# A change to a kernel

A Trainium2 kernel in Tile. Each change is traced through the code before it is run; then its result is given, and at the end why.

## The inputs

From the reference program:

~~~python
D_MODEL = 1024
BATCH = 1
SEQ = 512
DEPTH = 4
CHUNK = 64
N_MIXERS = 3
EPS = 1e-6
POOL_WINDOWS = (2, 4, 8, 16)
N_POOL_GROUPS = len(POOL_WINDOWS)
POOL_GROUP = D_MODEL // N_POOL_GROUPS
SB_HEAD_DIM = 64
SB_HEADS = D_MODEL // SB_HEAD_DIM
Q_BLOCK = 128
S5_GROUP = 16
S5_GROUPS = D_MODEL // S5_GROUP
S5_STATE = 64
S5_DT_MIN = 1e-3
S5_DT_MAX = 1e-1
MEM_LEN = 256
XA_HEADS = 4
XA_HEAD_DIM = D_MODEL // XA_HEADS
D_FF = ((8 * D_MODEL // 3 + 127) // 128) * 128
CONV_WIDTH = 3
N_POOL_LAYERS = (DEPTH + 2) // 3
N_SB_LAYERS = (DEPTH + 1) // 3
N_S5_LAYERS = DEPTH // 3
DEPTH_2 = 2
D_MIX = D_MODEL
N_GROUPS = 4
GROUP_WIDTH = D_MIX // N_GROUPS
HEAD_DIM = 64
GROUP_HEADS = GROUP_WIDTH // HEAD_DIM
MLA_Q_LORA = D_MODEL // 4
MLA_KV_LORA = D_MODEL // 8
MLA_NOPE = HEAD_DIM
MLA_ROPE = HEAD_DIM // 2
MLA_V = HEAD_DIM
ROPE_BASE = 10000.0
DIFF_QK = HEAD_DIM // 2
IDX_HEADS = 8
IDX_DIM = 32
TOPK_MAX = 256
NUM_BUCKETS = 32
MAX_DISTANCE = 128
NORM_EPS = 1e-6
NEG = -1e30
def setup_inputs(seed=0):
    out = dict(first_inputs(seed))
    for name, value in second_inputs(seed + 1).items():
        if name != "x":
            out[name + "_2"] = value
    return out
def setup_inputs(seed=0):
    import zlib
    import numpy as np
    out = dict(_drawn_inputs(seed))
    spreads = {}
    factors = {'s5_a_re': 8.0,
     's5_a_im': 2.996,
     's5_log_dt': 3.078,
     's5_b_re': 3.983,
     's5_b_im': 4.035,
     's5_c_re': 4.004,
     's5_c_im': 4.049,
     'xa_norm_g': 8.0,
     'mem_norm_g': 7.109,
     'ffn_conv_b': 3.369,
     'mla_qa_g_2': 8.0,
     'mla_kva_g_2': 8.0,
     'diff_lambda_2': 4.036,
     'diff_subln_g_2': 3.488}
    for name, (base, spread) in spreads.items():
        noise = np.random.default_rng([zlib.crc32(name.encode()), seed]).standard_normal(out[name].shape)
        drawn = base * np.exp(spread * noise) if base else spread * noise
        out[name] = __import__('jax').numpy.asarray(drawn.astype(out[name].dtype))
    for name, factor in factors.items():
        out[name] = (out[name] * factor).astype(out[name].dtype)
    return out
~~~

## The kernel

This version passes the check below. Parts that the changes do not touch are left out, as marked.

~~~python
import math
from contextlib import ExitStack
import concourse.bass as bass
import concourse.tile as tile
from concourse import mybir
F32 = mybir.dt.float32
F32R = mybir.dt.float32r
BF16 = mybir.dt.bfloat16
I32 = mybir.dt.int32
AF = mybir.ActivationFunctionType
ALU = mybir.AluOpType
PSUM = bass.MemoryType.PSUM
DRAM = bass.MemoryType.DRAM
D, S, MEM, DEPTH, DFF = 1024, 512, 256, 4, 2816
# ... lines 15 to 17 left out
NB = S // 128
FB = DFF // 128
# ... lines 20 to 23 left out
for _l in range(DEPTH):
    for _n in ("mixg", "xag", "memg", "ffng"):
        _vec(f"{_n}{_l}", 8)
    for _k in range(3):
        _vec(f"cw{_l}_{_k}", 2 * FB)
    _vec(f"cb{_l}", 2 * FB)
# ... lines 30 to 40 left out
_SPL = (("a_cq", 256), ("a_ckv", 128), ("a_krope", 32), ("a_gate", 256), ("b_q", 256), ("b_k", 256), ("b_v", 256),
        ("b_gate", 256), ("c_q", 256), ("c_k", 256), ("c_v", 256), ("c_qidx", 256), ("c_kidx", 32), ("c_widx", 8),
# ... lines 43 to 51 left out
WINI = {n: i for i, n in enumerate(WIN)}
# ... lines 53 to 67 left out
class Ker:
    def __init__(self, ctx, tc, I, out, dbg=None, upto=99):
        self.ctx, self.tc, self.nc, self.I, self.out, self.dbg, self.upto = ctx, tc, tc.nc, I, out, dbg, upto
# ... lines 71 to 73 left out
        self.wp = P("w")
        self.ap_ = P("act")
# ... lines 76 to 79 left out
        self.ident = self.cp.tile([128, 128], F32, name="ident")
# ... lines 81 to 87 left out
        nc.sync.dma_start(self.ident, I["ident"])
        nc.vector.memset(self.ones[:, 0:1], 1.0 / 1024)
        nc.vector.memset(self.ones[:, 1:2], 1.0 / 256)
        nc.vector.memset(self.ones[:, 2:3], 1.0 / 128)
        nc.vector.memset(self.ones[:, 3:4], 1.0)
    def v(self, name, i):
        o, n = VEC[name]
        assert i < n
        return self.vec[:, o + i:o + i + 1]
# ... lines 97 to 103 stand in the diff
        return self.psp.tile(list(shape), F32, tag="po", name=name, bufs=1)
    def zps(self, shape=(128, 512), name="z"):
        return self.psp.tile(list(shape), F32, tag="z", name=name, bufs=2)
    def trps(self, shape=(128, 512), name="tr"):
        return self.psp.tile(list(shape), F32, tag="tr", name=name, bufs=2)
    nload, share = 0, 0
    def split(self, hi, lo, src, g=None, pool=False):
        nc = self.nc
        if g is None:
            nc.scalar.activation(hi, src, AF.Copy)
            (nc.gpsimd if pool else nc.vector).tensor_sub(lo, src, hi.bitcast(F32))
        else:
# ... lines 116 to 122 stand in the diff
        w = n // len(aps)
        for i, a in enumerate(aps):
            self.nc.sync.dma_start(raw[:, i * w:(i + 1) * w], a)
        self.nload += 1
        self.split(hi[:, :n], lo[:, :n], raw[:, :n], pool=self.share and self.nload % self.share == 0)
        return hi, lo
    def mm3(self, ps, w, x, first, last):
# ... lines 130 to 133 left out
    def lin(self, ps, wname, m, xs, k0=0, last=True):
        W = self.I[wname]
        n = len(xs)
        for p in range(0, n, 8):
            c = min(8, n - p)
            hi, lo = self.wload(W[m][:, (k0 + p) * 128:(k0 + p + c) * 128], c * 128)
            for i in range(c):
                s = slice(i * 128, (i + 1) * 128)
# ... lines 142 to 144 left out
    def sumsq(self, blocks, fast=False):
        nc = self.nc
        s = None
        for i, b in enumerate(blocks):
# ... lines 149 to 158 left out
    def rsq(self, sq, col, n=S, ncol=1):
        nc = self.nc
        nb = n // 128
        ps = self.trps([128, nb], name="rps")
        for b in range(nb):
            for i, t in enumerate(sq):
# ... lines 165 to 171 left out
    def bcast(self, rt, n=S, tag="rb"):
        nc = self.nc
        ps = self.trps([128, n], name="rbps")
        for b in range(n // 128):
            nc.tensor.transpose(ps[:, b * 128:(b + 1) * 128], rt[:, b:b + 1].to_broadcast([128, 128]), self.ident)
        rb = self.T((128, n), tag=tag, name=tag, bufs=2 if tag == "rb" else 1)
        nc.scalar.activation(rb, ps, AF.Copy)
# ... lines 179 to 181 left out
    def splits(self, blocks, gname):
        out = []
        for k, b in enumerate(blocks):
            x = self.A(name="xs")
            self.split(x[:, 0, :], x[:, 1, :], b, self.v(gname, k))
            out.append(x)
# ... lines 188 to 193 left out
    def dump(self, name, blocks=None):
        if self.dbg is not None and name in self.dbg:
            for k, b in enumerate(blocks or self.h):
                self.nc.sync.dma_start(self.dbg[name][:, k, :], b)
    pool_w = {}
    def pool_raw(self, j, g):
        raw = self.T((128, 512), name="pw")
        self.nc.sync.dma_start(raw, self.I["pool_w"][j * 2 + g // 2][:, (g % 2) * 512:(g % 2 + 1) * 512])
        self.pool_w[j, g] = raw
    def pool_mixer(self, l, j, kv):
        nc = self.nc
        with self.tc.tile_pool(name=f"pool{l}", bufs=1) as mp:
            pss = []
            def products(g):
# ... lines 208 to 210 left out
                for k in range(2):
                    x = self.A(name="px")
                    self.split(x[:, 0, :], x[:, 1, :], self.h[2 * g + k], self.v(f"mixg{l}", 2 * g + k))
                    xs.append(x)
                w = mp.tile([128, 2, 512], F32R, tag="pw", name="pw", bufs=2)
                self.split(w[:, 0, :], w[:, 1, :], self.pool_w[j, g])
                for m in range(2):
                    ps = (self.pops if (g, m) == (1, 1) else self.acc if (g, m) in ((1, 0), (2, 0)) else self.zps)(
                        name="plps")
                    for k in range(2):
                        c = slice((m * 2 + k) * 128, (m * 2 + k + 1) * 128)
                        self.mm3(ps, (w[:, 0, c], w[:, 1, c]), (xs[k][:, 0, :], xs[k][:, 1, :]), k == 0, k == 1)
                    pss.append(ps)
# ... lines 224 to 231 left out
            for g in range(4):
                for m in range(2):
                    kb = 2 * g + m
# ... lines 235 to 237 left out
                    nc.vector.scalar_tensor_tensor(hn[:, 16:], pss[kb], self.v(f"poolsc{j}", kb), rb, op0=ALU.mult,
                                                   op1=ALU.mult)
                    nc.gpsimd.tensor_sub(self.h[kb], self.h[kb], hn[:, 16:])
                    cur, w_ = hn, 1
                    while w_ < win:
# ... lines 243 to 249 left out
                    nc.vector.scalar_tensor_tensor(self.h[kb], cur[:, 16:], 1.0 / win, self.h[kb], op0=ALU.mult,
# ... lines 251 to 254 left out
    def tok_major(self, xs, wname, i0, ncols, ntok, put):
        nb = ntok // 128
        for q in range(ncols // 256):
            pss = [self.acc([128, 2, 256], name="vps") for _ in range((nb + 1) // 2)]
            for kp in range(2):
                hi, lo = self.wload(self.I[wname][i0 + 2 * q + kp], 1024)
                for k in range(4):
                    kk = kp * 4 + k
                    c = slice(k * 256, (k + 1) * 256)
                    for b in range(nb):
                        t = slice(b * 128, (b + 1) * 128)
# ... lines 266 to 269 left out
            yield
# ... lines 271 to 287 left out
    def mem_kv(self, l, kvp):
        nc = self.nc
        K = lambda name, shape: self.T(shape, tag="kvt", name=name, bufs=2)
        kt = kvp.tile([128, KB, 2, MEM], F32R, tag="kt", name="kt")
        vt = kvp.tile([128, 2, 2, D], F32R, tag="vt", name="vt")
        def work():
            ms = []
            for k in range(KB):
                mt = self.T((128, MEM), name="mt") if l == 0 else K("mt", (128, MEM))
                nc.sync.dma_start(mt, self.I["mem"][:, k, :])
                if k % 2 == 0:
                    x = self.A((128, 2, 2, MEM), name="mx")
                self.split(x[:, k % 2, 0, :], x[:, k % 2, 1, :], mt, self.v(f"memg{l}", k))
                ms.append(x[:, k % 2])
            yield
            for mp in range(KB // 2):
                ps = self.acc([128, 2, MEM], name="kps")
                for i in range(2):
                    hi, lo = self.wload(self.I["xa_wk"][l * 8 + 2 * mp + i], 1024)
                    for k in range(KB):
                        s = slice(k * 128, (k + 1) * 128)
# ... lines 309 to 314 left out
                self.split(kt[:, 2 * mp:2 * mp + 2, 0, :], kt[:, 2 * mp:2 * mp + 2, 1, :], t)
                yield
            def put(ps, b, c0, n):
                t = K("vf", (128, n))
                nc.scalar.activation(t, ps, AF.Copy, scale=self.rtm[:, b:b + 1])
                self.split(vt[:, b, 0, c0:c0 + n], vt[:, b, 1, c0:c0 + n], t)
            yield from self.tok_major(ms, "xa_wv", l * 8, D, MEM, put)
        return kt, vt, work()
    def cross_attention(self, l, kt, vt):
# ... lines 324 to 327 left out
        with self.tc.tile_pool(name=f"xa{l}", bufs=1) as mp:
            def queries(hd):
                qs = []
                pss = []
                for i in range(2):
                    pss.append(self.acc(name="qps"))
                    self.lin(pss[i], "xa_wq", l * 8 + hd * 2 + i, xs)
                for ps in pss:
                    t = self.T(name="qf")
                    nc.vector.tensor_mul(t, ps, nr.rb)
                    q = self.A(name="q")
                    self.split(q[:, 0, :], q[:, 1, :], t)
                    qs.append(q)
                return qs
            def attend(hd, qs):
                probs = []
                for bp in range(2):
                    z = self.zps([128, 2, MEM], name="xz")
                    for i in range(2):
                        b = 2 * bp + i
                        t = slice(b * 128, (b + 1) * 128)
# ... lines 349 to 353 left out
                    nc.vector.tensor_reduce(sm[:, 0:2], z, axis=mybir.AxisListType.X, op=ALU.max)
                    nc.vector.tensor_scalar_mul(sm[:, 2:4], sm[:, 0:2], -1.0 / 16)
                    p = mp.tile([128, 2, MEM], F32, tag="p", name="p", bufs=4)
                    for i in range(2):
                        nc.scalar.activation(p[:, i, :], z[:, i, :], AF.Exp, scale=1.0 / 16, bias=sm[:, 2 + i:3 + i],
                                             accum_out=sm[:, 4 + i:5 + i])
                    nc.vector.reciprocal(sm[:, 6:8], sm[:, 4:6])
                    for i in range(2):
                        nc.vector.tensor_scalar_mul(p[:, i, :], p[:, i, :], sm[:, 6 + i:7 + i])
                    probs.append(p)
                pts = []
                for mb in range(2):
                    tr = self.trps(name="ptp")
                    for b in range(NB):
                        nc.tensor.transpose(tr[:, b * 128:(b + 1) * 128],
                                            probs[b // 2][:, b % 2, mb * 128:(mb + 1) * 128], self.ident)
                    pt = mp.tile([128, 2, S], F32R, tag="pt", name="pt", bufs=2)
                    self.split(pt[:, 0, :], pt[:, 1, :], tr)
                    pts.append(pt)
                for d in range(2):
                    ps = self.pops(name="ops")
# ... lines 375 to 378 left out
                    o = self.A(name="o")
                    self.split(o[:, 0, :], o[:, 1, :], ps)
                    os_.append(o)
            q = [queries(0), queries(1)]
            attend(0, q[0])
            q.append(queries(2))
            attend(1, q[1])
            q.append(queries(3))
# ... lines 387 to 389 left out
    def project(self, xs, wname, m0, k0=0, late=0):
        n = len(xs) - late
        pss = []
        for m in range(5 if late else 0):
            ps = (self.acc if m < 3 else self.zps)(name="wps")
            self.lin(ps, wname, m0 + m, xs[:n], k0, last=False)
            pss.append(ps)
        W = self.I[wname]
        g = 8 // late if late else 1
        for m in range(KB):
            if m < len(pss):
# ... lines 401 to 405 left out
                for i in range(late):
                    c = slice((m % g * late + i) * 128, (m % g * late + i + 1) * 128)
# ... lines 408 to 412 left out
    def ffn(self, l):
# ... lines 414 to 417 left out
        def up(i):
            cs = []
            for part in range(2):
                m = part * FB + i
                ps = self.acc(name="ups")
                self.lin(ps, "ffn_w_up", l * 2 * FB + m, xs)
                u = self.T((128, 2 + S), name="u")
                nc.gpsimd.memset(u[:, 0:2], 0.0)
                nc.vector.tensor_mul(u[:, 2:], ps, nr.rb)
                c = self.T(name="c")
                nc.scalar.activation(c, u[:, 2:], AF.Identity, scale=self.v(f"cw{l}_2", m), bias=self.v(f"cb{l}", m))
                nc.vector.scalar_tensor_tensor(c, u[:, 1:1 + S], self.v(f"cw{l}_1", m), c, op0=ALU.mult, op1=ALU.add)
                nc.vector.scalar_tensor_tensor(c, u[:, 0:S], self.v(f"cw{l}_0", m), c, op0=ALU.mult, op1=ALU.add)
                cs.append(c)
            nc.scalar.activation(cs[1], cs[1], AF.Silu)
            p = self.T(name="p")
            nc.gpsimd.tensor_mul(p, cs[0], cs[1])
            x = self.A(name="hid")
            self.split(x[:, 0, :], x[:, 1, :], p)
            self.tick(ticks)
            return x
        def down(hid, k0):
            self.project(hid, "ffn_w_down", l * 8, k0)
        a = [up(i) for i in range(0, 8)]
        b = [up(i) for i in range(8, 12)]
        down(a, 0)
        b += [up(i) for i in range(12, 16)]
# ... lines 445 to 448 left out
    def sb_attention(self, l, kvwork):
# ... lines 450 to 452 left out
        with self.tc.tile_pool(name="sb", bufs=1) as mp:
            one = self.ones[:, 3:4]
            vts = [self.A((128, D), F32, name="v") for _ in range(NB)]
            def put(ps, b, c0, n):
                nc.scalar.activation(vts[b][:, c0:c0 + n], ps, AF.Copy, scale=nr.rt[:, b:b + 1])
# ... lines 458 to 460 left out
            def queries(pr):
                qk = []
                for part in range(2):
                    ps = self.acc(name="qkps")
                    self.lin(ps, "sb_wqk", part * 8 + pr, xs)
                    t = mp.tile([128, S], F32, tag="qk", name="qk", bufs=4)
                    nc.vector.tensor_mul(t, ps, nr.rb)
                    qk.append(t)
                return qk
            def attend(pr, qk):
                q, k = qk
                po = self.pops()
                rows = [slice(0, 64), slice(64, 128)]
                for qb in range(NB):
                    n = 128 * (qb + 1)
                    zs = [self.zps([128, n], name="sz") for _ in range(2)]
                    for z, r in zip(zs, rows):
                        nc.tensor.matmul(z, q[r, qb * 128:n], k[r, :n], start=True, stop=False)
                    for z in zs:
                        nc.tensor.matmul(z[:, n - 128:], self.identb, self.sbmask, start=False, stop=True)
                    ats = []
                    for z in zs:
                        beta = self.T((128, n), name="beta")
                        om = self.T((128, n), name="om")
                        nc.scalar.activation(beta, z, AF.Sigmoid, scale=0.125)
                        nc.scalar.activation(om, z, AF.Sigmoid, scale=-0.125)
                        pc = mp.tile([128, S + 1], F32, tag="pc", name="pc", bufs=2)
# ... lines 488 to 491 left out
                        tr = self.trps([128, n], name="atp")
                        for kb in range(qb + 1):
                            c = slice(kb * 128, (kb + 1) * 128)
                            nc.tensor.transpose(tr[:, c], beta[:, c], self.ident)
                        at = self.T((128, n), name="at")
                        nc.vector.tensor_copy(at, tr)
                        ats.append(at)
                    for kb in range(qb + 1):
                        c = slice(kb * 128, (kb + 1) * 128)
                        for hd in range(2):
                            head = pr * 2 + hd
                            nc.tensor.matmul(po[rows[hd], qb * 128:n], vts[kb][:, head * 64:head * 64 + 64],
                                             ats[hd][:, c], start=kb == 0, stop=kb == qb)
                if pr % 2 == 0:
                    of.append(self.A((128, 2, S), F32, name="of"))
                nc.scalar.activation(of[-1][:, pr % 2, :], po, AF.Copy)
            def parts(pr):
                o = self.A(name="o")
                self.split(o[:, 0, :], o[:, 1, :], of[pr // 2][:, pr % 2, :])
                os_.append(o)
# ... lines 512 to 514 left out
            for pr in range(8):
                nxt = queries(pr + 1) if pr < 7 else None
                next(kvwork, 0)
                next(kvwork, 0)
                if pr == 6:
                    for p in range(6):
                        parts(p)
                attend(pr, qk)
                qk = nxt
                if pr > 5:
                    parts(pr)
# ... lines 526 to 534 left out
    def s5_params(self):
# ... lines 536 to 545 left out
        with self.tc.tile_pool(name="s5p", bufs=1) as mp:
            X = {}
            for n in ("a_re", "a_im", "dt"):
                X[n] = mp.tile([128, 32], F32, name="s5" + n)
                nc.sync.dma_start(X[n], self.I["s5_" + n])
# ... lines 551 to 573 left out
            _, dt = expm1(X["dt"], 32)
            zr = mp.tile([128, 32], F32, name="zr")
            zi = mp.tile([128, 32], F32, name="zi")
            V.tensor_mul(zr, X["a_re"], dt)
            V.tensor_mul(zi, X["a_im"], dt)
# ... lines 579 to 582 left out
            for i, m in enumerate(mult):
# ... lines 584 to 586 left out
            yield
# ... lines 588 to 590 left out
            yield
# ... lines 592 to 626 left out
            pr = mp.tile([128, 9, 32], F32, name="pr")
# ... lines 628 to 688 left out
    def s5_outs(self):
        nc = self.nc
        V = nc.vector
        with self.tc.tile_pool(name="s5q", bufs=1) as mp:
            pall = mp.tile([128, 640], F32, name="pall")
            nc.sync.dma_start(pall, self.psc)
            pr = pall[:, 0:288].rearrange("p (a b) -> p a b", b=32)
# ... lines 696 to 777 left out
        for pc in range(4):
# ... lines 779 to 802 left out
    def s5_mixer(self, l, kvwork):
# ... lines 804 to 807 left out
        with self.s5ctx:
# ... lines 809 to 841 left out
            def states(pc, ms):
# ... lines 843 to 868 left out
                X = self.A((128, 2, 8, 64), F32, name="X")
                nc.gpsimd.memset(X[:, :, :, 0:1], 0.0)
                up, dn = slice(0, 64), slice(64, 128)
# ... lines 872 to 875 left out
                nc.gpsimd.tensor_sub(X[up, 0, :, 1:], t1[up], t2[up])
                nc.gpsimd.tensor_sub(X[up, 1, :, 1:], t1[dn], t2[dn])
# ... lines 878 to 881 left out
                V.tensor_add(X[dn, 0, :, 1:], t1[up], t2[up])
                V.tensor_add(X[dn, 1, :, 1:], t1[dn], t2[dn])
                return X
            def outputs(pc, X, ts):
                yp = [self.trps([128, 8, 64], name="yp") for _ in range(2)]
                for hf in range(2):
                    T8, o = ts[hf]
                    for g in range(8):
                        y = yp[g % 2][:, hf * 4 + g // 2, :]
                        nc.tensor.matmul(y, T8[:, g, :], Us[pc][:, hf * 8 + g, :], start=True, stop=False)
                        nc.tensor.matmul(y, o[:, g, :], X[:, g % 2, hf * 4 + g // 2, :], start=False, stop=True)
                for g2 in range(2):
                    ys = self.T((128, 8, 64), name="ys")
                    nc.scalar.activation(ys, yp[g2], AF.Gelu_apprx_tanh)
# ... lines 896 to 898 left out
            X = states(0, ms)
            next(kvwork, 0)
            for pc in range(4):
# ... lines 902 to 905 left out
                outputs(pc, X, ts)
                next(kvwork, 0) if pc == 0 else None
                X = nxt
# ... lines 909 to 914 left out
            for k in range(KB):
                y = self.T((128, 8, 64), name="y5")
                nc.sync.dma_start(y, ysc[k * 128:(k + 1) * 128])
                x = self.A(name="yx")
                pm = lambda a: a.rearrange("p (c j) -> p c j", j=8)
                src = y.rearrange("p j c -> p c j")
                nc.scalar.activation(pm(x[:, 0, :]), src, AF.Copy)
                V.tensor_sub(pm(x[:, 1, :]), src, pm(x[:, 0, :]).bitcast(F32))
                xs.append(x)
            for m in range(KB):
# ... lines 925 to 928 left out
                pv = self.acc(name="pv")
                self.lin(pv, "s5_w_glu", m, xs)
                V.tensor_mul(sg, sg, pv)
                nc.gpsimd.tensor_add(self.h[m], self.h[m], sg)
    def bias_tiles(self, bp):
# ... lines 934 to 939 left out
        for dst, c0, n in ((rs, 0, 512), (rs1, 512, 128)):
            oh = self.T((32, n), name="oh")
            nc.sync.dma_start(oh, self.I["onehot"][:, c0:c0 + n])
            ps = self.zps([12, n], name="rps")
# ... lines 944 to 948 left out
        yield
        for hh in range(12):
            t = self.T(name="tz")
            nc.sync.dma_start(t, bass.AP(tensor=rsc.tensor, offset=rsc.offset + hh * 640, ap=[[1, 128], [1, 512]]))
            ps = self.zps(name="fps")
            nc.tensor.matmul(ps, flip, t, start=True, stop=True)
            b = self.T(name="bz")
            nc.scalar.activation(b, ps, AF.Copy)
            nc.gpsimd.memset(b[0:64, 448:512], NEG)
            nc.sync.dma_start(self.bsc[hh], b)
            yield
    def bias(self, hh):
        t = self.b2p.tile([128, 512], F32, tag="bias", name="bias", bufs=3)
        self.nc.sync.dma_start(t, self.bsc[hh])
        return t
    def consts2(self, bp):
# ... lines 965 to 968 left out
        nc.sync.dma_start(mk, self.I["cmask"])
        self.cmask = bp.tile([128, 128], BF16, name="cmaskb")
        nc.vector.tensor_copy(self.cmask, mk)
# ... lines 972 to 975 left out
        pr = self.T((128, 2, 2, 32), name="lpr")
        nc.vector.tensor_mul(pr, lt[:, :, 0::2, :], lt[:, :, 1::2, :])
        sm = self.T((128, 2, 2), tag="r8", name="lsm", bufs=2)
        nc.vector.tensor_reduce(sm, pr, axis=mybir.AxisListType.X, op=ALU.add)
        nc.scalar.activation(sm, sm, AF.Exp)
# ... lines 981 to 985 left out
    def pv(self, po, qb, p, v, n):
        nc = self.nc
        tr = self.trps([128, n], name="atp")
        for kb in range(qb + 1):
            c = slice(kb * 128, (kb + 1) * 128)
            nc.tensor.transpose(tr[:, c], p[:, c], self.ident)
        at = self.T((128, n), name="at")
        nc.scalar.activation(at, tr, AF.Copy)
        for kb in range(qb + 1):
            nc.tensor.matmul(po, at[:, kb * 128:(kb + 1) * 128], v(kb), start=kb == 0, stop=kb == qb)
    def biased_exp(self, z, bias, nmax, total, n):
        nc = self.nc
        e = self.T((128, n), name="be")
        nc.vector.tensor_tensor_reduce(e, z, bias, -1.0, 3e38, op0=ALU.add, op1=ALU.min, accum_out=nmax)
        nc.scalar.activation(e, e, AF.Exp, scale=-1.0, bias=nmax, accum_out=total)
        return e
    def normalized(self, po, total):
        rec = self.T((128, 8), tag="rec", name="rec", bufs=2)
        self.nc.vector.reciprocal(rec, total)
        o = self.T((128, NB, 2, 64), name="ot")
        self.nc.vector.tensor_mul(o.rearrange("p b h d -> p h b d"), po,
                                  rec.rearrange("p (h b) -> p h b", b=NB)[:, :, :, None].to_broadcast([128, 2, NB, 64]))
        return o
    def gated(self, st, gname, i, o, g=None):
        nc = self.nc
        tr = self.trps(name="rtr")
        for b in range(NB):
            nc.tensor.transpose(tr[:, b * 128:(b + 1) * 128], o[:, b].rearrange("p h d -> p (h d)"), self.ident)
        p = self.T(name="yp")
        nc.vector.scalar_tensor_tensor(p, tr, 0.5 if g is None else g, st["gate", gname][:, i, :], op0=ALU.mult,
                                       op1=ALU.mult)
        y = self.A(name="y")
        self.split(y[:, 0, :], y[:, 1, :], p)
        st["y", gname, i] = y
    def stack(self, parts, order):
        nc = self.nc
        t = self.b2p.tile([96, 4, 512], F32R, tag="stk", name="stk", bufs=2)
        for s, part in enumerate(order):
            nc.sync.dma_start(t[32 * s:32 * s + 32].bitcast(F32),
                              parts[:, part, :].rearrange("(g p) n -> p g n", g=4))
        return t
    def diff_attn(self, j, st, vbc, pr):
        nc = self.nc
        dq, dk = self.stack(st["dq"][pr], (0, 1, 0)), self.stack(st["dk"][pr], (0, 0, 1))
        if True:
            po = self.pops((128, 2, NB, 64))
            ss = self.T((128, 8, 4), tag="ss", name="ss", bufs=2)
            for hl in range(2):
                head = pr * 2 + hl
                bias = [self.bias(head * 2 + m) for m in range(2)]
                for qb in range(NB):
                    n = 128 * (qb + 1)
                    i = hl * NB + qb
                    es = []
                    for m in range(2):
                        z = self.zps([128, n], name="dz")
                        nc.tensor.matmul(z, dq[:, hl * 2 + m, qb * 128:n], dk[:, hl * 2 + m, :n], start=True, stop=True)
                        es.append(self.biased_exp(z, bias[m][:, 512 - n:], ss[:, i, 2 + m:3 + m], ss[:, i, m:m + 1], n))
                    c = self.T((128, 2), tag="sm", name="dsm", bufs=6)
                    nc.vector.reciprocal(c[:, 0:1], ss[:, i, 1:2])
                    nc.vector.scalar_tensor_tensor(c[:, 1:2], ss[:, i, 0:1], self.lam[:, j:j + 1], c[:, 0:1],
                                                   op0=ALU.mult, op1=ALU.mult)
                    nc.vector.scalar_tensor_tensor(es[0], es[1], c[:, 1:2], es[0], op0=ALU.mult, op1=ALU.add)
                    self.pv(po[:, hl, qb, :], qb, es[0], lambda kb: vbc[:, kb, head * 64:head * 64 + 64], n)
                    yield
            o = self.normalized(po, ss[:, :, 0])
# ... lines 1052 to 1054 left out
            nc.vector.tensor_reduce(r, sq, axis=mybir.AxisListType.X, op=ALU.add)
            nc.vector.tensor_scalar(r, r, 1.0 / 64, EPS, op0=ALU.mult, op1=ALU.add)
            nc.gpsimd.tensor_tensor(r, r, self.mhalf[:, :8], op=ALU.pow)
            nc.vector.tensor_scalar_mul(r, r, 0.5 * (1.0 - (0.8 - 0.6 * math.exp(-0.3 * j))))
            of = o.rearrange("p b h d -> p (b h) d")
            nc.vector.tensor_mul(of, of, r[:, :, None].to_broadcast([128, 8, 64]))
            while ("gate", "b") not in st:
                yield
            self.gated(st, "b", pr, o, self.v(f"subg{j}", 0))
            yield
    def mla(self, j, st, pr):
        nc = self.nc
        va = st["va"]
        if True:
            po = self.pops((128, 2, NB, 64))
            ss = self.T((128, 8, 4), tag="ss", name="ss", bufs=2)
            for hl in range(2):
                head = pr * 2 + hl
                q, k = st["qh"][pr][:, hl, :], st["kh"][pr][:, hl, :]
                for qb in range(NB):
                    n = 128 * (qb + 1)
                    i = hl * NB + qb
                    z = self.zps([128, n], name="mz")
                    nc.tensor.matmul(z, q[:, qb * 128:n], k[:, :n], start=True, stop=False)
                    nc.tensor.matmul(z[:, n - 128:], self.identb, self.cmask, start=False, stop=True)
                    nc.vector.tensor_reduce(ss[:, i, 1:2], z, axis=mybir.AxisListType.X, op=ALU.max)
                    nc.vector.tensor_scalar_mul(ss[:, i, 2:3], ss[:, i, 1:2], -1.0)
                    e = self.T((128, n), name="me")
                    nc.scalar.activation(e, z, AF.Exp, bias=ss[:, i, 2:3], accum_out=ss[:, i, 0:1])
                    self.pv(po[:, hl, qb, :], qb, e, lambda kb: va[:, kb, head * 64:head * 64 + 64], n)
                    yield
            o = self.normalized(po, ss[:, :, 0])
            while ("gate", "a") not in st:
                yield
            self.gated(st, "a", pr, o)
            yield
    def dsa_select(self, j, iq, ks, wt, sel):
        nc = self.nc
        ixs = {}
        for qb in range(1, NB):
            n = 128 * (qb + 1)
            ix = ixs[qb] = self.b2p.tile([128, n], F32, tag=f"ix{qb}", name="ix", bufs=1)
            nc.gpsimd.memset(ix, 0.0)
            nc.gpsimd.memset(ix[0:64, n - 64:n], NEG)
            for hh in range(8):
                z = self.zps([128, n], name="iz")
                nc.tensor.matmul(z, iq[hh // 4][:, hh % 4, qb * 128:n], ks[:, :n], start=True, stop=True)
                t = self.T((128, n), name="ir")
                w = wt[:, qb * 8 + hh:qb * 8 + hh + 1]
# ... lines 1104 to 1109 left out
                if hh % 2:
                    yield
        for qb in range(1, NB):
            ix = ixs[qb]
            for r in range(16):
                m8 = self.T((128, 8), tag="m8", name="m8", bufs=2)
                nc.vector.max(m8, ix)
                nc.vector.match_replace(ix, m8, ix, -3e38)
                yield
            nc.vector.tensor_scalar(sel[qb], ix, -2e38, NEG, op0=ALU.is_gt, op1=ALU.mult)
            yield
    def dsa(self, j, st, vbc, sel):
        nc = self.nc
        cq, ck = st["cq"], st["ck"]
        for pr in range(2):
            po = self.pops((128, 2, NB, 64))
            ss = self.T((128, 8, 4), tag="ss", name="ss", bufs=2)
            bts = [self.bias(8 + pr * 2 + hl) for hl in range(2)]
            for qb in range(NB):
                n = 128 * (qb + 1)
                zs = [self.zps([128, n], name="cz") for _ in range(2)]
                for hl in range(2):
                    rows = slice(hl * 64, hl * 64 + 64)
                    nc.tensor.matmul(zs[hl], cq[rows, pr, qb * 128:n], ck[rows, pr, :n], start=True, stop=True)
                for hl in range(2):
                    head = pr * 2 + hl
                    i = hl * NB + qb
                    bias = bts[hl][:, 512 - n:]
                    if qb:
                        bs = self.T((128, n), name="bs")
                        nc.gpsimd.tensor_add(bs, bias, sel[qb])
                        bias = bs
                    e = self.biased_exp(zs[hl], bias, ss[:, i, 2:3], ss[:, i, 0:1], n)
                    self.pv(po[:, hl, qb, :], qb, e, lambda kb: vbc[:, kb, 256 + head * 64:256 + head * 64 + 64], n)
                    yield
            o = self.normalized(po, ss[:, :, 0])
            while ("gate", "c") not in st:
                yield
            self.gated(st, "c", pr, o)
            yield
    def second(self, bp):
        nc = self.nc
        V = nc.vector
        self.tick(99)
        gg = bp.tile([128, 8], F32, name="gg")
        o1, _ = VEC["fin"]
        o2, _ = VEC["ng0"]
        V.tensor_mul(gg, self.vec[:, o1:o1 + 8], self.vec[:, o2:o2 + 8])
        for j in range(2):
            xs = []
            if j == 0:
                for k in range(KB):
                    x = self.A(name="xs")
                    self.split(x[:, 0, :], x[:, 1, :], self.h[k], gg[:, k:k + 1])
                    xs.append(x)
                sq = None
                sq2 = self.T(name="sq2")
                for k in range(KB):
# ... lines 1168 to 1170 left out
                    nc.scalar.activation(t2, self.h[k], AF.Square, scale=self.v("fin", k))
# ... lines 1172 to 1177 left out
                ps = self.trps([128, NB], name="rps")
                for b in range(NB):
# ... lines 1180 to 1202 left out
    def mixer2(self, j, xs, nr, bp):
        nc = self.nc
        V = nc.vector
        F = lambda name, shape=(128, 2, 512): bp.tile(list(shape), F32, tag="f", name=name, bufs=3)
        E = lambda name: self.T((128, 512), tag="kvt", name=name, bufs=2)
        st = {}
# ... lines 1209 to 1216 left out
        def raw(name):
# ... lines 1218 to 1220 left out
        def blk(name, dst, scale=None, ns=3, na=0):
            ps = raw(name)
            if scale is None:
                V.tensor_mul(dst, ps, nr.rb)
            else:
                V.scalar_tensor_tensor(dst, ps, scale, nr.rb, op0=ALU.mult, op1=ALU.mult)
            pump(ns, na)
            return dst
        def gate(gname, ns, na):
            gt = self.A((128, 2, 512), F32, name="gate")
            for i in range(2):
                g = blk(f"{gname}_gate{i}", E("g"), None, 0, 0)
                nc.scalar.activation(gt[:, i, :], g, AF.Tanh, scale=0.5)
                V.scalar_tensor_tensor(gt[:, i, :], gt[:, i, :], 1.0, g, op0=ALU.add, op1=ALU.mult)
                if i:
                    st["gate", gname] = gt
                pump(ns, na)
        def parts(name, scale=None):
            t = blk(name, E("bt"), scale)
            x = self.A(name="bx")
            self.split(x[:, 0, :], x[:, 1, :], t)
# ... lines 1242 to 1247 left out
        KX = blk("KX", E("KX"))
        ks = bp.tile([96, 512], F32R, tag="ks", name="ks")
        for i in range(3):
            nc.scalar.activation(ks[32 * i:32 * i + 32], KX[0:32], AF.Copy)
        V.tensor_sub(ks[64:96], KX[0:32], ks[0:32].bitcast(F32))
        iq = [self.stack(parts(f"c_qidx{i}"), (0, 1, 0)) for i in range(2)]
        wp = self.trps([128, 32], name="wtp")
        for b in range(NB):
            nc.tensor.transpose(wp[:, 8 * b:8 * b + 8], KX[96:104, b * 128:(b + 1) * 128], self.ident[96:104, 96:104])
        wt = bp.tile([128, 32], F32, tag="wt", name="wt")
        V.tensor_copy(wt, wp)
        sel = {qb: bp.tile([128, 128 * (qb + 1)], BF16, tag=f"sel{qb}", name="sel") for qb in range(1, NB)}
        select = self.dsa_select(j, iq, ks, wt, sel)
        kh = st["kh"] = [self.A((128, 2, 512), F32, name="kh") for _ in range(2)]
# ... lines 1262 to 1264 left out
        for m in range(2):
            for r in (64, 96):
                nc.gpsimd.tensor_add(kh[m][r:r + 32], k1[64:96, None, :].to_broadcast([32, 2, 512]),
                                     k2[64:96, None, :].to_broadcast([32, 2, 512]))
        cqs, sqs = [], []
        for i in range(2):
            t = blk(f"a_cq{i}", E("cq"))
            sq = self.T(name="sq", tag="sq", bufs=2)
            nc.scalar.activation(sq, t, AF.Square)
            sqs.append(sq)
            x = self.A(name="cqx")
            self.split(x[:, 0, :], x[:, 1, :], t, self.v(f"qag{j}", i))
            cqs.append(x)
# ... lines 1278 to 1280 left out
        t = blk("a_ckv0", E("ckv"))
        sq = self.T(name="sq", tag="sq", bufs=2)
        nc.scalar.activation(sq, t, AF.Square)
        x = self.A(name="ckx")
        self.split(x[:, 0, :], x[:, 1, :], t, self.v(f"kvag{j}", 0))
        rk = self.rsq([sq], self.ones[:, 2:3])
        rbk = self.bcast(rk)
        st["dq"] = [parts("b_q0", 32 ** -0.5)]
        hi, lo = self.wload(self.I["mla_w_uq"][j], 1024)
        qh = st["qh"] = [self.A((128, 2, 512), F32, name="qh") for _ in range(2)]
        for m in range(4):
            ps = self.acc(name="uqps")
            for k in range(2):
                c = slice((m * 2 + k) * 128, (m * 2 + k + 1) * 128)
                self.mm3(ps, (hi[:, c], lo[:, c]), (cqs[k][:, 0, :], cqs[k][:, 1, :]), k == 0, k == 1)
            V.tensor_mul(qh[m // 2][:, m % 2, :], ps, qtab)
            pump(1, 0)
        st["dk"] = [parts("b_k0")]
        st["dq"].append(parts("b_q1", 32 ** -0.5))
        st["dk"].append(parts("b_k1"))
        hi, lo = self.wload(self.I["mla_w_ukv"][j], 512)
        for m in range(2):
            ps = self.acc(name="ukps")
            c = slice(m * 128, (m + 1) * 128)
            self.mm3(ps, (hi[:, c], lo[:, c]), (x[:, 0, :], x[:, 1, :]), True, True)
            for i in range(2):
                rows = slice(64 * i, 64 * i + 64)
                V.tensor_mul(kh[m][0:64, i, :], ps[rows], rbk[rows])
        va = st["va"] = F("va", (128, 4, 256))
        for b2 in range(2):
            ps = self.acc([128, 2, 256], name="vaps")
            for i in range(2):
                b = 2 * b2 + i
                tk = slice(b * 128, (b + 1) * 128)
                self.mm3(ps[:, i, :], (x[:, 0, tk], x[:, 1, tk]), (hi[:, 256:512], lo[:, 256:512]), True, True)
                nc.scalar.activation(va[:, b, :], ps[:, i, :], AF.Copy, scale=rk[:, b:b + 1])
        pump(2, 0)
        vbc = bp.tile([128, NB, 512], F32, tag="vbc", name="vbc")
        def attention():
            for pr in range(2):
                yield from self.mla(j, st, pr)
                yield from self.diff_attn(j, st, vbc, pr)
            while "ck" not in st:
                yield
            for _ in select:
                pass
            yield from self.dsa(j, st, vbc, sel)
        att = attention()
        def put(ps, b, c0, n):
            nc.scalar.activation(vbc[:, b, c0:c0 + n], ps, AF.Copy, scale=nr.rt[:, b:b + 1])
        for _ in self.tok_major(xs, "w_in_v", j * 4, 512, S, put):
            pump(4, 4)
        gate("a", 3, 2)
        gate("b", 3, 2)
        cq, ck = F("cq"), F("ck")
        for i in range(2):
            blk(f"c_q{i}", cq[:, i, :], 64 ** -0.5, 3, 2)
        for i in range(2):
            blk(f"c_k{i}", ck[:, i, :], None, 3, 2)
        st["cq"], st["ck"] = cq, ck
        gate("c", 3, 3)
        for i in range(2):
            c = blk(f"d_c{i}", E("dc"), None, 3, 3)
            ps = raw(f"d_h{i}")
            V.tensor_mul(c, c, ps)
            nc.gpsimd.tensor_mul(c, c, nr.rb)
            cv = E("cv")
            nc.scalar.activation(cv, c, AF.Copy, scale=self.v(f"cv{j}_2", i))
            for k in (1, 0):
# ... lines 1350 to 1352 left out
            ps = raw(f"d_b{i}")
            V.tensor_mul(cv, cv, ps)
            nc.gpsimd.tensor_mul(cv, cv, nr.rb)
            pump(3, 3)
            g = blk(f"d_gate{i}", E("g"), None, 0, 0)
            V.scalar_tensor_tensor(cv, cv, 0.5, g, op0=ALU.mult, op1=ALU.mult)
            nc.scalar.activation(g, g, AF.Tanh, scale=0.5)
            V.scalar_tensor_tensor(cv, g, 1.0, cv, op0=ALU.add, op1=ALU.mult)
            y = self.A(name="y")
            self.split(y[:, 0, :], y[:, 1, :], cv)
            st["y", "d", i] = y
            pump(3, 3)
        for _ in att:
            pass
        self.project([st["y", g, i] for g in "abdc" for i in range(2)], "w_out", j * 8, late=2)
    def first(self):
        nc = self.nc
        self.mhalf = self.cp.tile([128, 16], F32, name="mhalf")
        nc.vector.memset(self.mhalf, -0.5)
        self.icnt = self.cp.tile([128, 64], F32, name="icnt")
        self.identb = self.cp.tile([128, 128], BF16, name="identb")
        nc.vector.tensor_copy(self.identb, self.ident)
# ... lines 1375 to 1405 left out
        with self.tc.tile_pool(name="b2", bufs=1) as bp:
# ... lines 1407 to 1415 left out
def body(tc, I, out, dbg=None, upto=99):
    with ExitStack() as ctx:
        Ker(ctx, tc, I, out, dbg, upto).run()
def prep(inputs):
# ... lines 1420 to 1423 left out
    def fm(w):
        w = np.asarray(w)
        K, M = w.shape
        return w.reshape(K // 128, 128, M // 128, 128).transpose(2, 1, 0, 3).reshape(M // 128, 128, K)
    def tm(w):
        w = np.asarray(w)
        K, M = w.shape
# ... lines 1431 to 1456 left out
    out["ident"] = np.eye(128, dtype=np.float32)
    ic = np.zeros((128, 64), np.float32)
    for gi, win in enumerate(WINDOWS):
# ... lines 1460 to 1479 left out
    out["s5_dt"] = gp(np.repeat(g["s5_log_dt"][0][:, None], 64, axis=1))
# ... lines 1481 to 1493 left out
    for l in range(2):
        c = lambda n: w2[l][:, COL[n][0]:COL[n][0] + COL[n][1]]
        kr = c("a_krope")
        krs = np.concatenate([kr[:, 16:], kr[:, :16]], axis=1)
# ... lines 1498 to 1500 left out
        for n in WIN:
            if n == "KX":
                cols.append(np.concatenate([ki, krs, kr, c("c_widx"), z], axis=1))
            else:
                cols.append(c(n[:-1])[:, int(n[-1]) * 128:int(n[-1]) * 128 + 128])
        blocks.append(fm(np.concatenate(cols, axis=1)))
    out["w_in"] = np.concatenate(blocks)
    out["w_in_v"] = np.concatenate([
        tm(np.concatenate([w2[l][:, COL[n][0]:COL[n][0] + 256] for n in ("b_v", "c_v")], axis=1)) for l in range(2)])
    uq = []
    for l in range(2):
        w = g["mla_w_uq_2"][l].reshape(256, 4, 96)
        w = np.concatenate([w, w[:, :, 80:96], w[:, :, 64:80]], axis=2)
        uq.append(w.reshape(2, 128, 4, 128).transpose(1, 2, 0, 3).reshape(128, 1024))
    out["mla_w_uq"] = np.stack(uq)
    wk = g["mla_w_ukv_2"].reshape(2, 128, 4, 128)
    out["mla_w_ukv"] = np.concatenate([wk[..., :64].reshape(2, 128, 256), wk[..., 64:].reshape(2, 128, 256)], axis=2)
# ... lines 1518 to 1550 left out
    arrays, I = {}, {}
    for name, a in prep(inputs).items():
        arrays[f"in_{name}_dram"] = a
        I[name] = nc.dram_tensor(f"in_{name}_dram", a.shape, mybir.dt.from_np(a.dtype), kind="ExternalInput").ap()
# ... lines 1555 to 1560 left out
~~~

## The check

Each version is built for the chip and then run in the instruction-level simulator with its race detector on. The run must end, and the outputs must be finite and agree with the reference within bounds. A version can fail by a data race, a semaphore race, a deadlock, NaN or inf, wrong values, a read of memory that it has not written, or a refusal by the build. The simulator fills memory that was never written with NaN and refuses most reads of bytes that still belong to an earlier tile. Tile gives a tile its slot at its first write; tiles of one tag take their slots in the order in which the code first writes them, while other ready work may be reordered; a deadlock over slots is found when the kernel is built.

## Change 1, to the kernel above

~~~diff
--- before.py
+++ after.py
@@ -97,7 +97,7 @@
     def T(self, shape=(128, 512), dt=F32, bufs=8, tag="t", name="t"):
         return self.tp.tile(list(shape), dt, tag=tag, name=name, bufs=bufs)
     def A(self, shape=(128, 2, 512), dt=F32R, name="a"):
-        return self.ap_.tile(list(shape), dt, tag="a", name=name, bufs=18)
+        return self.ap_.tile(list(shape), dt, tag="a", name=name, bufs=15)
     def acc(self, shape=(128, 512), name="acc"):
         return self.psp.tile(list(shape), F32, tag="acc", name=name, bufs=3)
     def pops(self, shape=(128, 512), name="po"):
@@ -116,7 +116,7 @@
             nc.scalar.activation(hi, src, AF.Copy, scale=g)
             nc.vector.scalar_tensor_tensor(lo, src, g, hi.bitcast(F32), op0=ALU.mult, op1=ALU.subtract)
     def wload(self, ap, n):
-        raw = self.wp.tile([128, 1024], F32, tag="wr", name="wr", bufs=2)
+        raw = self.wp.tile([128, 1024], F32, tag="wr", name="wr", bufs=3)
         hi = self.wp.tile([128, 1024], F32R, tag="wh", name="wh", bufs=3)
         lo = self.wp.tile([128, 1024], F32R, tag="wl", name="wl", bufs=3)
         aps = ap if isinstance(ap, list) else [ap]
~~~

### Trace

1. Hunk one, `def A`: tag "a" in pool "act" goes from `bufs=18` to `bufs=15`. Shape and dtype are unchanged: 2 x 512 x 4 B = 4 KiB per partition per slot. Every `self.A(...)` caller shares those slots.
Hunk two, `wload`: tag "wr" in pool "w" goes from `bufs=2` to `bufs=3`, 1024 x 4 B = 4 KiB more. "wh" and "wl" stay at 3. No index, bank or semaphore line changes.

2. Space: minus 3 x 4 KiB plus 4 KiB gives 8 KiB less per partition. Space shrinks, so the allocation cannot overflow through this diff.

3. "wr" with three slots. Each raw tile is written by `dma_start(raw[:, i * w:(i + 1) * w], a)` and read by the `split` into `hi` and `lo`. Does the third slot permit a stale read? `split` reads `raw[:, :n]`, and the loop of DMAs covers exactly n columns with `w = n // len(aps)`. A deeper ring only lets one more load run ahead; the later load still waits for its slot's release. Nothing is lost there.

4. Tag "a" in cross attention. `lin(..., xs)` there needs 8 input blocks; taking them from `splits`, they hold 8 slots. Then `queries(0)` and `queries(1)` add 4, making 12, and the two `o` tiles of `attend(0)` make 14. q0 is read only by the score products, so its two slots come back and `queries(2)` fits at 14. `attend(1)` wants two more, and q1 is free once its scores are done, before its `o` is split. `queries(3)` then fits as well: its projections into "acc" do not need the new q slots first. Fifteen slots suffice there, on the printed lines.

5. Tag "a" in the FFN. Lines 414 to 417 are left out, but `self.lin(ps, "ffn_w_up", l * 2 * FB + m, xs)` contracts over D = 1024, hence 8 blocks with `x[:, 0, :]`/`x[:, 1, :]` parts. `splits` is the printed maker of such a list: one `self.A(name="xs")` per block, 8 slots. All 8 are read until `up` for the layer's last hidden block.
`a = [up(i) for i in range(0, 8)]` writes one `x = self.A(name="hid")` each. Trips: up(0) takes slot 9, up(3) slot 12, up(6) slot 15. up(7) asks for a sixteenth. With 18 slots this left two spare; with 15 it is one short.

6. Can any of the fifteen be released before up(7)'s `split` writes?
A hidden tile a[0] is read by `down(a, 0)`, that is `project(hid, "ffn_w_down", ...)`, with `late=0`, so `n = 8` and output blocks run `for m in range(KB)`. Lines 401 to 405 are hidden, but each of the 8 outputs must sum all eight hidden blocks, and a[0]'s last reader belongs to m = 7. One `wload` of `c * 128` = 1024 columns serves one m in `lin`, and its `hi`/`lo` hold until the i = 7 product, which reads a[7]. "wh" and "wl" have 3 slots, so m = 0, 1, 2 can be loaded and m = 3 cannot. The read by m = 7 is never reached, so a[0] to a[6] stay held.

7. Could the xs tiles come free instead, with later `up` calls running ahead of a[7]? up(12) to up(15) are written after `down(a, 0)`, and tiles of one tag get their first writes in code order. Their `wload` tiles therefore stand behind all eight loads of `down(a)`, stuck at m = 3. Calls past up(7) also each leave a `p = self.T(name="p")` waiting for an "a" slot, and tag "t" has only 8. So the xs slots are not released either. The cycle is closed: a[7] waits for a slot, each slot waits for `down(a)` or for a later `up`, and both wait for a[7]. Reordering ready work does not break it, since none of these is ready.

8. Remaining place, briefly: in `sb_attention`, 8 xs, 4 `vts` and the 4 `mx` tiles from `mem_kv` (one per two k) come to 16 live together, before `of` is asked for. Where `kvwork` starts is partly hidden, yet its pressure points the same way. The FFN cycle does not depend on it.

9. Weighing: the extra raw buffer is harmless and space shrinks. The certain fault is the slot cycle at up(7) of the first layer's FFN, found on every schedule. The forecast is a deadlock over tag "a", reported when the kernel is built, before any value is computed.

Verdict before the run: it deadlocks (chance of passing: 3 in 100).

### Result

The version deadlocked.

~~~text
DeadlockException: Deadlock detected!
Tile mt_5524 (needed by I-5525, InstDMACopy from kernel.py::297) is waiting for a slot of tag 'kvt' of pool 'tmp' (bufs=2); all of that tag's slots are held by mt_5515, mt_5520.
Tile hid_2834 (needed by I-2835, InstActivation from kernel.py::113) is waiting for a slot of tag 'a' of pool 'act' (bufs=15); all of that tag's slots are held by hid_2069, hid_2217, hid_2321, hid_2420, hid_2542, hid_2640, hid_2737, xs_1927, xs_1930, xs_1933, xs_1936, xs_1939, xs_1942, xs_1945, xs_1948.
Tile wh_3338 (needed by I-3341, InstActivation from kernel.py::113) is waiting for a slot of tag 'wh' (without tag= or offset=, a tile's tag is its name) of pool 'w' (bufs=3); all of that tag's slots are held by wh_3242, wh_3274, wh_3306.
Tile wr_3433 (needed by I-3436, InstDMACopy from kernel.py::125) is waiting for a slot of tag 'wr' (without tag= or offset=, a tile's tag is its name) of pool 'w' (bufs=3); all of that tag's slots are held by wr_3337, wr_3369, wr_3401.
Tile pc_5790 (needed by I-5791, InstMemset from kernel.py::488) is waiting for a slot of tag 'pc' (without tag= or offset=, a tile's tag is its name) of pool 'sb' (bufs=2); all of that tag's slots are held by pc_5758, pc_5770.
If the tiles on a line above must be live at the same time, raise bufs= for their tag or give some of them another tag.
  line 1556, in kernel: with tile.TileContext(nc) as tc:
~~~

## Trying a fix

Steps 5 to 7 found this: `hid_2834` is up(7)'s tile, and the fifteen holders are seven `hid` plus eight `xs`; three `wh` holders stall the down products. `bufs=15` is the fault. Seventeen admits the eighth hidden tile, leaving one spare, and pays for the third `wr` slot.

~~~diff
--- before.py
+++ after.py
@@ -98,5 +98,5 @@
         return self.tp.tile(list(shape), dt, tag=tag, name=name, bufs=bufs)
     def A(self, shape=(128, 2, 512), dt=F32R, name="a"):
-        return self.ap_.tile(list(shape), dt, tag="a", name=name, bufs=15)
+        return self.ap_.tile(list(shape), dt, tag="a", name=name, bufs=17)
     def acc(self, shape=(128, 512), name="acc"):
         return self.psp.tile(list(shape), F32, tag="acc", name=name, bufs=3)
~~~

up(7) takes slot 16, so `down(a, 0)` can run and release all eight hidden tiles. Space equals the passing kernel's: one 4 KiB slot less in "a", one more in "wr". The risk is `sb_attention`: 8 `xs`, 4 `vts`, 4 `mx` and two `of` make 18, but the second `of` should get a slot once the independent `kvwork` releases `mx`. Left-out lines of `s5_mixer` and `mixer2` remain a smaller risk. Chance of passing: 82 in 100.

The patched version passed the check.

The run confirms that seventeen slots let the build finish and the outputs agree; it was not run on a chip. The patch cures the fault and keeps one of the three "a" slots saved, along with the third "wr" slot. The space total is the original one, so the 8 KiB saving is given up. The forecast's order in `sb_attention` rests partly on left-out lines, and sixteen slots went untested.

## Why change 1 failed

The rule is Tile's own: a first write waits until a slot of its tag is free, and a slot is freed only after its tile's last use. A consumer that needs all its inputs together therefore needs a slot for each of them, beside the tiles still to be read. With `bufs=18` the lines were safe, since 8 + 8 = 16 let `down(a, 0)` run and free its inputs.

On a chip. The build stops while the instructions are being ordered, so no program exists and nothing reaches a chip.

The trace in hindsight. The forecast was right, by the real cause. Step 5 decided it with "up(7) asks for a sixteenth", and step 6's limit of three loads agrees with the message.

Step 7 argues from up(12) and covers up(8) to up(11), which also precede `down(a, 0)`, only by a remark on `p`. Since all `up` calls read `xs`, its finding stands.

Steps 5 to 7 leaned on left-out lines for `xs` and for the body of `project`; the holders' names settle the first. Step 8's 16 live tiles are 8 + 4 + 4 as printed, but when `kvwork` starts is partly unseen, and the message's lines on `mt_5524` and `pc_5790`, which are numbered later than `hid_2834`, do not show that place to be short by itself. The patched version, with 17 slots, passes there too.

To carry over. When a change lowers `bufs` of a tag shared by inputs and results, add the inputs still to be read to all results that one consumer needs together, and check that the consumer can finish without a first write that would find no free slot of that tag.
